# A change to a kernel

A Trainium2 kernel in raw Bass for eight cores. Each change is traced through the code before it is run; then its result is given, and at the end why.

## The inputs

From the reference program:

~~~python
D_MODEL = 1024
BATCH = 8
SEQ = 2048
DEPTH = 1
DEC_BATCH = 128
DEC_SEQ = 4
PAST_LEN = 16384
N_META = 16
POOL_WIDTH = D_MODEL
POOL_WINDOWS = (2, 4, 8, 16)
N_POOL_GROUPS = 4
POOL_GROUP = POOL_WIDTH // N_POOL_GROUPS
POOL_BUF = max(POOL_WINDOWS) - 1
MLSTM_WIDTH = 2 * D_MODEL
N_HEADS = 4
HEAD_DIM = MLSTM_WIDTH // N_HEADS
CHUNK = 64
EPS = 1e-6
N_IN = 2 * POOL_WIDTH + 5 * MLSTM_WIDTH + 2 * N_HEADS + 2 * D_MODEL
def setup_inputs(seed: int = 0) -> dict:
    key = jax.random.key(seed)
    ks = jax.random.split(key, 20)
    f32 = jnp.float32
    def nrm(k, shape, s):
        return jax.random.normal(k, shape, f32) * s
    f_bias = jnp.linspace(3.0, 6.0, N_HEADS, dtype=f32)
    gate_bias = jnp.concatenate([nrm(ks[9], (DEPTH, N_HEADS), 0.1),
                                 f_bias[None] + nrm(ks[10], (DEPTH, N_HEADS), 0.1)], axis=-1)
    return {
        'x_prompt': nrm(ks[0], (BATCH, SEQ, D_MODEL), 1.0),
        'x_sample': nrm(ks[1], (DEC_BATCH, DEC_SEQ, D_MODEL), 1.0),
        'state_pool': nrm(ks[2], (DEPTH, DEC_BATCH, POOL_BUF, POOL_WIDTH), 1.0),
        'state_C': nrm(ks[3], (DEPTH, DEC_BATCH, N_HEADS, HEAD_DIM, HEAD_DIM), HEAD_DIM ** -0.5),
        'state_n': nrm(ks[4], (DEPTH, DEC_BATCH, N_HEADS, HEAD_DIM), 1.0),
        'state_m': nrm(ks[5], (DEPTH, DEC_BATCH, N_HEADS), 1.0),
        'meta_tokens': nrm(ks[6], (N_META, D_MODEL), 1.0),
        'norm_g': 1.0 + nrm(ks[7], (DEPTH, D_MODEL), 0.02),
        'w_in': nrm(ks[8], (DEPTH, D_MODEL, N_IN), D_MODEL ** -0.5),
        'gate_bias': gate_bias,
        'w_pool': nrm(ks[11], (DEPTH, N_POOL_GROUPS, POOL_GROUP, POOL_GROUP), POOL_GROUP ** -0.5),
        'pool_scale': 1.0 + nrm(ks[12], (DEPTH, POOL_WIDTH), 0.02),
        'mh_norm_g': 1.0 + nrm(ks[13], (DEPTH, MLSTM_WIDTH), 0.02),
        'w_branch_pool': nrm(ks[14], (DEPTH, POOL_WIDTH, D_MODEL), POOL_WIDTH ** -0.5),
        'w_branch_mlstm': nrm(ks[15], (DEPTH, MLSTM_WIDTH, D_MODEL), MLSTM_WIDTH ** -0.5),
        'w_out': nrm(ks[16], (DEPTH, D_MODEL, D_MODEL), D_MODEL ** -0.5),
        'final_g': 1.0 + nrm(ks[17], (D_MODEL,), 0.02),
    }
~~~

## The kernel

This version passes the check below. Parts that the changes do not touch are left out, as marked.

~~~python
import math
import numpy as np
import concourse.bass as bass
import concourse.mybir as mybir
from concourse.bass_utils import run_bass_kernel_spmd
F32 = mybir.dt.float32
BF16 = mybir.dt.bfloat16
AF = mybir.ActivationFunctionType
ALU = mybir.AluOpType
AX = mybir.AxisListType
D = 1024
NIN = 14344
# ... lines 13 to 70 left out
def _struct_consts():
# ... lines 72 to 88 left out
    pf.add("ET", et)
# ... lines 90 to 92 left out
    pb.add("ET", et)
# ... lines 94 to 109 left out
def build():
# ... lines 111 to 166 left out
    wcol = keep("wcol", [128, 136])
# ... lines 168 to 214 left out
    kw = [keep("kw%d" % i, [128, 512], BF16) for i in range(2)]
# ... lines 216 to 225 left out
    vE = keep("vE", [128, 512], BF16)
# ... lines 227 to 230 left out
    vmeta = keep("vmeta", [128, 512], BF16)
# ... lines 232 to 264 left out
    def cfs(name):
        o, r, c = pf.off[name]
        return cf[0:r, o:o + c]
# ... lines 268 to 277 left out
        return (c - 1) % 4
    def quarters(ap):
        return ap.rearrange("p (r x) -> p r x", x=32)[:, :, 0:16]
    def sixteens(ap):
        return ap.rearrange("p (r x) -> p r x", x=16)
    blocks = []
    for j in range(2):
        blocks.append((("a", j), w_in, 0, C_A + 512 * j))
        blocks.append((("zp", j), w_in, 0, C_ZP + 512 * j))
    for h in range(NH):
        for what, c0 in (("q", C_Q), ("k", C_K), ("v", C_V), ("o", C_O), ("z", C_ZM)):
            blocks.append(((what, h), w_in, 0, c0 + 512 * h))
    for j in range(2):
        blocks.append((("gp", j), w_in, 0, C_GP + 512 * j))
        blocks.append((("bp", j), wbp, 0, 512 * j))
        blocks.append((("gm", j), w_in, 0, C_GM + 512 * j))
        blocks.append((("bm0", j), wbm, 0, 512 * j))
        blocks.append((("bm1", j), wbm, 1024, 512 * j))
    for j in range(2):
        blocks.append((("wo", j), wout, 0, 512 * j))
    NBLK = len(blocks)
    BI = {b[0]: i for i, b in enumerate(blocks)}
    pj_use = {}
    pj_free = []
    block_done = {}
    n_free = {"A": 0, "D": 0}
    def pj(key, eng, *used):
        pj_use[key] = len(pj_free)
        n_free[eng] += 1
        pj_free.append((eng, n_free[eng]))
        for b in used:
            block_done[b] = len(pj_free)
    tp_use = {}
    def tp(key):
        tp_use[key] = len(tp_use)
    def groups_after(t):
        return () if t == 0 or t % 4 else (0, 4) if t == 4 else (t,)
    def pj_pool(j, t):
        pj(("pool", j, t), "D")
        for g in groups_after(t):
            for dc in range(4):
                pj(("zp", j, g, dc), "A", ("zp", j))
                pj(("mix", j, g, dc), "D")
    GATE_ORDER = (4, 0, 1, 2, 3)
    for half in range(2):
        pj(("gb", half), "A")
    for t in range(19):
        if t < 17:
            tp(("x", t))
        if 1 <= t <= 17:
            pj(("a", 0, t - 1), "A", ("a", 0))
        if t >= 2:
            pj_pool(0, t - 2)
    for g in GATE_ORDER:
        pj(("gate", g), "A")
    for t in range(18):
        if t < 17:
            pj(("a", 1, t), "A", ("a", 1))
        if t > 0:
            pj_pool(1, t - 1)
    HEAD_FIRST = len(pj_free)
    n_pool = dict(n_free)
    for h in range(NH):
        pj(("q", h, 4, 0), "D", ("q", h))
        pj(("k", h, 0), "A", ("k", h))
        pj(("v", h, 0), "A", ("v", h))
        tp(("k", h, 0))
        pj(("o", h, 0), "A", ("o", h))
        if h > 0:
            tp(("y", h - 1, 16))
            tp(("y", h - 1, 0))
        pj(("z", h, 0), "A", ("z", h))
        for c in range(1, 17):
# ... lines 351 to 361 stand in the diff
    tp(("y", NH - 1, 0))
    P3_FIRST = len(pj_free)
    MERGE_ORDER = (0, 1, 2, 3, 4)
    OUT_ORDER = tuple(range(1, 17)) + (0,)
    def tiles_of(g):
        return (0,) if g == 4 else tuple(range(4 * g + 1, 4 * g + 5))
    def pj_merge(j, g):
        for dc in range(4):
            pj(("gp", j, g, dc), "A", ("gp", j))
            pj(("bp", j, g, dc), "D", ("bp", j))
        for dc in range(4):
            pj(("gm", j, g, dc), "A", ("gm", j))
            pj(("bm", j, g, dc), "D", ("bm0", j), ("bm1", j))
    for g in MERGE_ORDER:
        pj_merge(0, g)
    for i in range(6):
        if i < 5:
            pj_merge(1, MERGE_ORDER[i])
        if i > 0:
            for t in tiles_of(MERGE_ORDER[i - 1]):
                for j in range(2):
                    pj(("wo", t, j), "D", ("wo", j))
    BANKS = [PJ[0], PJ[1], CU[0], CU[1], NUM, SN]
    def bank_of(key):
        u = pj_use[key]
        if HEAD_FIRST <= u < P3_FIRST:
            return PJ[(u - HEAD_FIRST) % 2]
        return BANKS[(u if u < HEAD_FIRST else u - P3_FIRST) % 6]
    def pj_done(key):
        return pj_use[key] + 1
    def pj_read(key):
        return pj_free[pj_use[key]][1]
    def tp_done(key):
        return tp_use[key] + 1
    def cu_pos(h, c, dc):
        if dc >= 2:
            return 132 * h + 2 + 8 * c + dc - 2
        return 132 * h + dc if c == 0 else 132 * h + 8 * c + dc
    def cus_pos(h, c, dc):
        return 132 * h + 8 * c - 4 + dc
    def CH(h, c):
        return 16 * h + c
    def CE(h, c):
        return 17 * h + c + 1
    def sem(name):
        return nc.alloc_semaphore(name)
    cf_in, cb_in, id_in, vec_in, fg_in, ngr_in, rm_in, wg_in, wpl_in, smT_in, snT_in, hs_in = (
        sem(n + "_in") for n in ("cf", "cb", "id", "vec", "fg", "ngr", "rm", "wg", "wpl", "smT", "snT", "hs"))
    ring_in = [sem("ring_in%d" % i) for i in range(NSLOT)]
    x_in = [sem("x_in%d" % i) for i in range(3)]
    xr_in = [sem("xr_in%d" % i) for i in range(2)]
    yp_out = [sem("yp_out%d" % i) for i in range(3)]
    sC_in = [sem("sC_in%d" % i) for i in range(NSC)]
    C_out = [sem("C_out%d" % i) for i in range(NSC)]
    Cp_out = [sem("Cp_out%d" % i) for i in range(2)]
    ysp_out = [sem("ysp_out%d" % i) for i in range(2)]
    yspE_out, yTs_in, ypS_in, m_out, nTs_out, nTp_out, pools_copy, pools_out, poolp_out = (
        sem(n) for n in ("yspE_out", "yTs_in", "ypS_in", "m_out", "nTs_out", "nTp_out", "pools_copy", "pools_out", "poolp_out"))
    y_out = [sem("y_out%d" % i) for i in range(3)]
    pe_tp, pe_pj, pe_wcol, pe_decb, pe_S, pe_nd, pe_num, pe_snum, pe_cu = (
        sem("pe_" + n) for n in ("tp", "pj", "wcol", "decb", "S", "nd", "num", "snum", "cu"))
    act_sq, act_tp, act_pj, act_lf, act_dec, act_w, act_thr, act_GR, act_GRE, act_af, act_sqy, act_vm, act_vmeta, act_cb, act_ef = (
        sem("act_" + n) for n in ("sq", "tp", "pj", "lf", "dec", "w", "thr", "GR", "GRE", "af", "sqy", "vm", "vmeta", "cb", "ef"))
    dve_nfb, dve_xn, dve_dec, dve_w, dve_thr, dve_DM, dve_decb, dve_wcol, dve_nbS, dve_mnew, dve_mask, dve_cu, dve_nb, dve_den, dve_var, dve_varE, dve_yln, dve_ylnE = (
        sem("dve_" + n) for n in ("nfb", "xn", "dec", "w", "thr", "DM", "decb", "wcol", "nbS", "mnew", "mask", "cu", "nb", "den", "var", "varE", "yln", "ylnE"))
    dve_pj, dve_u, dve_y = (sem("dve_" + n) for n in ("pj", "u", "y"))
    pool_set, pool_wg, pool_QM, pool_rs, pool_G, pool_GE, pool_rstd, pool_rstdE, pool_cs, pool_ry = (
        sem("pool_" + n) for n in ("set", "wg", "QM", "rs", "G", "GE", "rstd", "rstdE", "cs", "ry"))
    def tensor_program(e):
        def bank(key):
            u = pj_use[key]
            first, n = (0, 6) if u < HEAD_FIRST else (HEAD_FIRST, 2) if u < P3_FIRST else (P3_FIRST, 6)
            if u - first >= n:
                eng, count = pj_free[u - n]
                if eng == "A":
                    e.wait_ge(act_pj, count)
# ... lines 438 to 447 left out
        def tokens(what, h, t):
            b = bank((what, h, t))
            w = weights((what, h))
            c0, c1 = cols(t)
            for kc in range(8):
                ins = e.matmul(out=b[:, :], lhsT=hnT[:, kc, c0:c1], rhs=w[:, kc, :], start=(kc == 0), stop=(kc == 7))
            ins.then_inc(pe_pj, 1)
# ... lines 455 to 476 left out
        def decays():
            e.wait_ge(cf_in, 16)
            e.wait_ge(dve_DM, 1)
            e.matmul(out=ST[:, 0:132], lhsT=cfs("ones4"), rhs=DM[:, :], start=True, stop=True).then_inc(pe_decb, 1)
        def columns():
# ... lines 482 to 484 left out
            for t in range(17):
                c0, c1 = cols(t)
                ins = e.matmul(out=ST[:, 256 + 8 * t:264 + 8 * t], lhsT=G3[0:36, c0:c1], rhs=cfs("sel"), start=True, stop=True)
# ... lines 488 to 492 left out
        def chunk_update(h, c, dc0):
            for dc in range(dc0, dc0 + 2):
                b = cu_bank(cu_pos(h, c, dc))
                if c == 0:
                    e.matmul(out=b[:, :], lhsT=kwE[:, dc * 128:(dc + 1) * 128], rhs=vmeta[:, :], start=True, stop=True).then_inc(pe_cu, 1)
                else:
                    e.matmul(out=b[:, :], lhsT=kw[c % 2][:, dc * 128:(dc + 1) * 128], rhs=vt[c % 2][:, :], start=True, stop=True).then_inc(pe_cu, 1)
        def sample_update(h, c, r0):
            e.wait_ge(act_vm, 4 * h + step_i(c) + 1)
            d0 = 128 * step_dc(c)
            for r in range(r0, r0 + 2):
                b = cu_bank(cus_pos(h, c, r))
                e.matmul(out=b[:, :], lhsT=kwE[32 * r:32 * r + 32, d0:d0 + 128], rhs=vm[step_i(c) % 2][32 * r:32 * r + 32, :], start=True, stop=True,
                         tile_position=(32 * r, 0)).then_inc(pe_cu, 1)
# ... lines 507 to 517 left out
        def k_transpose(h, c):
            tp_bank(("k", h, c))
            e.wait_ge(act_pj, pj_read(("k", h, c)))
            src = kwE if c == 0 else kw[c % 2]
# ... lines 522 to 524 left out
        def scores(h, c):
            e.wait_ge(act_tp, tp_done(("k", h, c)))
            if c == 0:
                e.wait_ge(dve_den, 17 * h)
                if h == 0:
                    e.wait_ge(dve_decb, 1)
                e.wait_ge(dve_pj, pj_read(("q", h, 4, 0)))
                for dc in range(4):
                    ins = e.matmul(out=ST[:, 0:128], lhsT=kTE[:, dc, :], rhs=qTE[:, dc, :], start=(dc == 0), stop=(dc == 3))
            else:
                e.wait_ge(dve_den, CE(h, c) - 1)
                q = qT[(c - 1) // 4 % 2]
                t0 = (c - 1) % 4 * 128
                for dc in range(4):
                    ins = e.matmul(out=ST[:, 0:128], lhsT=kT[:, dc, :], rhs=q[:, dc, t0:t0 + 128], start=(dc == 0), stop=(dc == 3))
            ins.then_inc(pe_S, 1)
        def mlstm(h, c):
            e.wait_ge(dve_mask, CE(h, c))
            q = qT[(c - 1) // 4 % 2]
            t0 = (c - 1) % 4 * 128
            for dc in range(4):
                e.matmul(out=ST[:, 130 + dc:131 + dc], lhsT=kw[c % 2][:, dc * 128:(dc + 1) * 128], rhs=ones_b[:, 0:1], start=True, stop=True)
            e.wait_ge(dve_nb, CE(h, c - 1))
            e.matmul(out=ST[:, 136:137], lhsT=SWT[:, :], rhs=ones_b[:, 0:1], start=True, stop=False)
            for dc in range(4):
                ins = e.matmul(out=ST[:, 136:137], lhsT=q[:, dc, t0:t0 + 128], rhs=nbP[:, 4 * h + dc:4 * h + dc + 1], start=False, stop=(dc == 3))
            ins.then_inc(pe_nd, 1)
            if CH(h, c) > 1:
                e.wait_ge(dve_yln, CH(h, c) - 1)
            e.matmul(out=NUM[:, :], lhsT=SWT[:, :], rhs=vt[c % 2][:, :], start=True, stop=False)
            for dc in range(4):
                e.wait_ge(act_cb, 4 * CH(h, c) - 3 + dc)
                ins = e.matmul(out=NUM[:, :], lhsT=q[:, dc, t0:t0 + 128], rhs=Cbf[:, dc, :], start=False, stop=(dc == 3))
            ins.then_inc(pe_num, 1)
        def mlstm_E(h):
            e.wait_ge(dve_mask, CE(h, 0))
            for dc in range(4):
                e.matmul(out=ST[:, 144 + 17 * dc:161 + 17 * dc], lhsT=kwE[:, dc * 128:(dc + 1) * 128], rhs=cbs("ET"), start=True, stop=True)
            e.matmul(out=ST[:, 136:137], lhsT=SWTE[:, :], rhs=ones_b[:, 0:1], start=True, stop=True)
            if h == 0:
                e.wait_ge(dve_nbS, 1)
            for dc in range(4):
                ins = e.matmul(out=ST[:, 216:232], lhsT=qTE[:, dc, :], rhs=nbS[:, 64 * h + 16 * dc:64 * h + 16 * dc + 16], start=(dc == 0), stop=(dc == 3))
            ins.then_inc(pe_nd, 1)
            if h > 0:
                e.wait_ge(dve_ylnE, h)
            e.matmul(out=SN[:, :], lhsT=SWTE[:, :], rhs=vE[:, :], start=True, stop=False)
        def sample_num(h, c):
            e.wait_ge(pool_cs, CH(h, c))
            for r in range(4):
                ins = e.matmul(out=SN[32 * r:32 * r + 32, :], lhsT=QM[:, step_dc(c), step_i(c), 32 * r:32 * r + 32], rhs=Csb[c % 2][:, r, :], start=False, stop=(c == 16),
                               tile_position=(0, 32 * r))
            ins.then_inc(pe_snum, 1)
        def head_tile_E(h):
            b = bank(("q", h, 4, 0))
            w = weights(("q", h))
            for fc in range(4):
                for kc in range(8):
                    ins = e.matmul(out=b[:, 128 * fc:128 * fc + 128], lhsT=w[:, kc, fc * 128:(fc + 1) * 128], rhs=hnT[:, kc, SEQ:SEQ + 128], start=(kc == 0), stop=(kc == 7))
            ins.then_inc(pe_pj, 1)
            tokens("k", h, 0)
            if h > 0:
                chunk_update(h - 1, 16, 2)
            tokens("v", h, 0)
            k_transpose(h, 0)
            tokens("o", h, 0)
            scores(h, 0)
            if h > 0:
                y_transpose(h - 1, 16)
            tokens("z", h, 0)
            if h > 0:
                y_transpose(h - 1, 0)
            mlstm_E(h)
            e.wait_ge(act_vmeta, h + 1)
            chunk_update(h, 0, 0)
        def head_chunk(h, c):
# ... lines 601 to 617 stand in the diff
        def pool_tile(j, t):
            b = bank(("pool", j, t))
            e.wait_ge(act_pj, pj_read(("a", j, t)))
            n = 64 if t == 0 else 128
            i = 17 * j + t
            for c4 in range(4):
                g = 2 * j + c4 // 2
                f0, f1 = c4 * 128, (c4 + 1) * 128
                o = b[:, c4 * n:(c4 + 1) * n]
                if t == 0:
                    e.matmul(out=o, lhsT=abf[i % 4][:, f0:f1], rhs=cbs("scur%d" % g), start=True, stop=False)
                    for k in range(2):
                        ins = e.matmul(out=o, lhsT=hs[k][:, 512 * j + f0:512 * j + f1], rhs=cbs("sh%d%d" % (k, g)), start=False, stop=(k == 1))
                else:
                    e.matmul(out=o, lhsT=abf[i % 4][:, f0:f1], rhs=cbs("cur%d" % g), start=True, stop=False)
                    if t == 1:
                        ins = e.matmul(out=o, lhsT=abf[(i - 1) % 4][:, f0:f1], rhs=cbs("meta%d" % g), start=False, stop=True)
                    else:
                        ins = e.matmul(out=o, lhsT=abf[(i - 1) % 4][:, f0:f1], rhs=cbs("prev%d" % g), start=False, stop=True)
            ins.then_inc(pe_pj, 1)
        def gain():
            e.wait_ge(ngr_in, 16)
            for half in range(2):
                e.matmul(out=bank(("gb", half))[:, :], lhsT=one_r[:, :], rhs=ngr[:, 512 * half:512 * half + 512], start=True, stop=True).then_inc(pe_pj, 1)
        def pool_group(j, t):
            g = 4 if t == 0 else t // 4 - 1
            n = 64 if g == 4 else 512
            p = pooled[(5 * j + t // 4) % 2]
            for dc in range(4):
                b = bank(("zp", j, t, dc))
                w = weights(("zp", j))
                for kc in range(8):
                    ins = e.matmul(out=shaped(b, g), lhsT=w[:, kc, dc * 128:(dc + 1) * 128], rhs=normed(kc, g), start=(kc == 0), stop=(kc == 7))
                ins.then_inc(pe_pj, 1)
                b = bank(("mix", j, t, dc))
                e.wait_ge(dve_pj, pj_read(("pool", j, t)))
                for cl in range(2):
                    ins = e.matmul(out=b[:, 0:n], lhsT=wpl[:, 2 * j + dc // 2, cl, (dc % 2) * 128:(dc % 2 + 1) * 128], rhs=p[:, dc // 2 * 2 + cl, 0:n], start=(cl == 0), stop=(cl == 1))
                ins.then_inc(pe_pj, 1)
        def pool_step(j, t):
            if j == 0 and t == 0:
                e.wait_ge(cb_in, 16)
                e.wait_ge(hs_in, 32)
            pool_tile(j, t)
            if j == 0 and t == 4:
                e.wait_ge(wpl_in, 16)
            for g in groups_after(t):
                pool_group(j, g)
        def pooling_first():
            for t in range(19):
                if t < 17:
                    x_transpose(t)
                if 1 <= t <= 17:
                    e.wait_ge(act_tp, tp_done(("x", t - 1)))
                    tokens("a", 0, t - 1)
                if t >= 2:
                    pool_step(0, t - 2)
        def pooling_second():
            e.wait_ge(pool_wg, 2)
            for g in GATE_ORDER:
                gates(g)
            for t in range(18):
                if t < 17:
                    tokens("a", 1, t)
                if t == 9:
                    decays()
                if t > 0:
                    pool_step(1, t - 1)
                if t == 9:
                    columns()
        def merge(j, i, g):
            n = 64 if g == 4 else 512
# ... lines 690 to 722 left out
        e.wait_ge(act_pj, n_pool["A"])
# ... lines 724 to 728 left out
        chunk_update(NH - 1, 16, 2)
        y_transpose(NH - 1, 16)
        y_transpose(NH - 1, 0)
        e.wait_ge(act_pj, pj_free[P3_FIRST - 1][1])
        e.wait_ge(dve_cu, 132 * NH)
        e.wait_ge(dve_ylnE, NH)
        for i, g in enumerate(MERGE_ORDER):
            merge(0, i, g)
        for i in range(6):
            if i < 5:
                merge(1, i, MERGE_ORDER[i])
            if i > 0:
                for t in tiles_of(MERGE_ORDER[i - 1]):
                    output(t)
    def scalar_program(e):
        def pj_evac(key, ins):
            ins.then_inc(act_pj, 1)
        def square(t):
            e.wait_ge(x_in[t % 3], 16 * (t // 3 + 1))
            if t > 0:
                e.wait_ge(act_sq, t)
            e.activation(out=sqd[:, :], in_=xt[t % 3][:, :], func=AF.Square, accum_out=ss[:, t:t + 1]).then_inc(act_sq, 1)
        def x_out(t):
            c0, c1 = cols(t)
            e.wait_ge(pe_tp, tp_done(("x", t)))
            e.activation(out=hnT[:, :, c0:c1], in_=TP[:, :].rearrange("p (c t) -> p c t", c=8), func=AF.Copy).then_inc(act_tp, 1)
        def gates(g):
            b = bank_of(("gate", g))
            n = 128 if g == 4 else 512
            c0 = 512 * g
            e.wait_ge(pe_pj, pj_done(("gate", g)))
            e.activation(out=igR[:, c0:c0 + n], in_=b[0:4, 0:n], func=AF.Identity, bias=vec[0:4, 32:33], scale=1.0)
            e.activation(out=lfR[:, c0:c0 + n], in_=b[32:36, 0:n], func=AF.Identity, bias=nfb[32:36, 0:1], scale=-1.0).then_inc(act_pj, 1)
        def gate_logs():
            e.wait_ge(act_pj, pj_read(("gate", 3)))
            e.activation(out=lfR[:, :], in_=lfR[:, :], func=AF.Exp).then_inc(act_ef, 1)
            e.wait_ge(act_ef, 1)
            e.activation(out=lfR[:, :], in_=lfR[:, :], func=AF.Ln, bias=1.0, scale=1.0).then_inc(act_lf, 1)
        def gate_exps():
            e.wait_ge(dve_dec, 1)
            e.activation(out=dec[:, :], in_=dec[:, :], func=AF.Exp).then_inc(act_dec, 1)
            e.wait_ge(dve_w, 1)
            e.activation(out=G3[0:4, :], in_=igR[:, :], func=AF.Exp, bias=LNK, scale=1.0).then_inc(act_w, 1)
            e.wait_ge(dve_thr, 1)
            e.activation(out=G3[32:36, :], in_=lfR[:, :], func=AF.Exp, bias=math.log(EPS), scale=2.0).then_inc(act_thr, 1)
        def copy_out(key, out, n=128, **kwargs):
            e.wait_ge(pe_pj, pj_done(key))
            b = bank_of(key)
            pj_evac(key, e.activation(out=out, in_=b[0:n, :], **kwargs))
        def k_out(h, c):
            e.wait_ge(pe_tp, tp_done(("k", h, c)))
            out = kTE if c == 0 else kT
            e.activation(out=out[:, :, :], in_=TP[:, 0:512].rearrange("p (c t) -> p c t", c=4), func=AF.Copy).then_inc(act_tp, 1)
        def y_out_T(h, c):
            if c == 0:
                if h > 0:
                    e.wait_ge(yspE_out, 16 * h)
            else:
                g = 4 * h + (c - 1) // 4
                t0 = (c - 1) % 4 * 128
                out = yTb[g % 2][:, :, t0:t0 + 128]
                if (c - 1) % 4 == 0 and g >= 2:
                    e.wait_ge(ysp_out[g % 2], 16 * (g // 2))
            e.wait_ge(pe_tp, tp_done(("y", h, c)))
            for mc in range(4):
                b = TP[:, 512 + mc * 128:640 + mc * 128]
                if c == 0:
                    ins = e.activation(out=sixteens(yTE[:, mc, :]), in_=quarters(b), func=AF.Copy, scale=hm[:, 4 * h + mc:4 * h + mc + 1])
                else:
                    ins = e.activation(out=out[:, mc, :], in_=b, func=AF.Copy, scale=hm[:, 4 * h + mc:4 * h + mc + 1])
            ins.then_inc(act_tp, 1)
        def head_tile_E(h):
            if h == 0:
                e.wait_ge(dve_wcol, 1)
            copy_out(("k", h, 0), kwE[:, :], func=AF.Copy, scale=wcol[:, h:h + 1])
# ... lines 804 to 809 stand in the diff
            copy_out(("o", h, 0), to[:, :], func=AF.Tanh, scale=0.5)
            if h > 0:
                y_out_T(h - 1, 16)
                e.wait_ge(act_GRE, h)
# ... lines 814 to 823 stand in the diff
        def mask_v(h, i):
            if 4 * h + i >= 2:
                p = 4 * h + i - 2
                e.wait_ge(pe_cu, cus_pos(p // 4, p % 4 * 4 + 4, 3) + 1)
            e.activation(out=vm[i % 2][:, :], in_=vE[:, :], func=AF.Copy, scale=cfs("EI")[:, i:i + 1]).then_inc(act_vm, 1)
        def cast(h, c, dc):
            e.wait_ge(dve_cu, cu_pos(h, c - 1, dc) + 1)
            if CH(h, c) > 1:
                e.wait_ge(pe_num, CH(h, c) - 1)
            e.activation(out=Cbf[:, dc, :], in_=Cst[h % 2][:, dc, :], func=AF.Copy, scale=decb[:, 4 * c + h:4 * c + h + 1]).then_inc(act_cb, 1)
        def gate_norm_E(h):
# ... lines 835 to 840 stand in the diff
                if 4 * h + g >= 2:
# ... lines 842 to 854 stand in the diff
            else:
                e.wait_ge(pool_G, CH(h, c) - 1)
            copy_out(("o", h, c), to[:, :], func=AF.Tanh, scale=0.5)
            if c > 1:
                y_out_T(h, c - 1)
            copy_out(("z", h, c), zs[:, :], func=AF.Silu)
            if c % 4 == 2 and c < 14:
                mask_v(h, c // 4 + 1)
            e.wait_ge(pool_G, CH(h, c))
            e.wait_ge(pool_rstd, CH(h, c))
            if c > 1:
                e.wait_ge(dve_yln, CH(h, c) - 1)
            elif h > 0:
                e.wait_ge(dve_ylnE, h)
            e.activation(out=GR[:, :], in_=zs[:, :], func=AF.Copy, scale=sm[:, 4:5]).then_inc(act_GR, 1)
        def pool_a(j, t):
            i = 17 * j + t
            key = ("a", j, t)
            if t in (0, 16):
                e.wait_ge(pe_pj, pj_done(key))
                if t == 16:
                    e.wait_ge(pools_out, 256 * (j + 1))
                elif j == 1:
                    e.wait_ge(poolp_out, 16)
                e.activation(out=af[:, :], in_=bank_of(key)[:, :], func=AF.Copy).then_inc(act_af, 1)
            if i >= 4:
                p = i - 3
                e.wait_ge(pe_pj, pj_done(("pool", p // 17, p % 17)))
            copy_out(key, abf[i % 4][:, :], func=AF.Copy)
        def pool_z(j, t):
            n = 64 if t == 0 else 512
            for dc in range(4):
                key = ("zp", j, t, dc)
                i = 20 * j + t + dc
                if i >= 2:
                    k = i - 2
                    e.wait_ge(dve_pj, pj_read(("mix", k // 20, k % 20 // 4 * 4, k % 4)))
                e.wait_ge(pe_pj, pj_done(key))
                pj_evac(key, e.activation(out=szp[i % 2][:, 0:n], in_=bank_of(key)[:, 0:n], func=AF.Silu))
        def pooling_first():
            square(0)
            for half in range(2):
                copy_out(("gb", half), gb[:, 512 * half:512 * half + 512], func=AF.Copy)
            for t in range(19):
                if t < 16:
                    square(t + 1)
                if t < 17:
                    x_out(t)
                if 1 <= t <= 17:
                    pool_a(0, t - 1)
                if t >= 2:
                    for g in groups_after(t - 2):
                        pool_z(0, g)
        def pooling_second():
            for g in GATE_ORDER:
                gates(g)
            for t in range(18):
                if t == 1:
                    gate_logs()
                if t == 5:
                    gate_exps()
                if t < 17:
                    pool_a(1, t)
                if t > 0:
                    for g in groups_after(t - 1):
                        pool_z(1, g)
        def merge(j, i, g):
            n = 64 if g == 4 else 512
            for half in range(2):
                for dc in range(4):
                    u = 8 * (5 * j + i) + 4 * half + dc
                    if u >= 2:
                        v = u - 2
                        e.wait_ge(dve_pj, pj_read((("bp", "bm")[v // 4 % 2], v // 40, MERGE_ORDER[v % 40 // 8], v % 4)))
                    key = (("gp", "gm")[half], j, g, dc)
                    e.wait_ge(pe_pj, pj_done(key))
                    pj_evac(key, e.activation(out=tg[u % 2][:, 0:n], in_=bank_of(key)[:, 0:n], func=AF.Tanh, scale=0.5))
        def output(i, t):
            n = 64 if t == 0 else 128
            e.wait_ge(dve_pj, pj_read(("wo", t, 1)))
# ... lines 935 to 958 left out
    def vector_program(e):
# ... lines 960 to 1008 left out
        def gate_decays():
            e.wait_ge(cf_in, 16)
            e.wait_ge(act_dec, 1)
            e.tensor_tensor(out=DM[:, :].rearrange("p (c h) -> p c h", h=4), in0=dec[:, :].unsqueeze(2).to_broadcast([4, 33, 4]),
                            in1=cfs("I4").unsqueeze(1).to_broadcast([4, 33, 4]), op=ALU.mult).then_inc(dve_DM, 1)
        def gate_columns():
# ... lines 1015 to 1017 left out
            e.tensor_copy(out=wcol[:, :], in_=ST[:, 256:392]).then_inc(dve_wcol, 1)
# ... lines 1019 to 1027 left out
        def chunk_state(h, c, dc0):
# ... lines 1029 to 1036 left out
            for dc in range(dc0, dc0 + 2):
                n = cu_pos(h, c, dc)
                if c > 0:
                    e.wait_ge(act_cb, 4 * CH(h, c) - 3 + dc)
                e.wait_ge(pe_cu, n + 1)
# ... lines 1042 to 1046 left out
        def sample_state(h, c, r0):
            cst = Css[(CH(h, c) - 1) % NSC]
            e.wait_ge(pool_cs, CH(h, c))
            for r in range(r0, r0 + 2):
                n = cus_pos(h, c, r)
                e.wait_ge(pe_cu, n + 1)
# ... lines 1053 to 1078 left out
        def head_tile_E(h):
# ... lines 1080 to 1093 left out
            e.tensor_tensor(out=SWTE[:, :], in0=ST[:, 0:128], in1=cfs("maskS"), op=ALU.mult).then_inc(dve_mask, 1)
# ... lines 1095 to 1099 left out
            e.tensor_tensor(out=qd[:, :], in0=ST[:, 216:232], in1=cfs("ET")[:, 0:16], op=ALU.mult).then_inc(*own.up())
# ... lines 1101 to 1108 left out
            e.scalar_tensor_tensor(out=sm[:, 8:9], in0=sm[:, 12:13], scalar=sm[:, 12:13], in1=wcol[:, 4 + h:5 + h], op0=ALU.mult, op1=ALU.max).then_inc(*own.up())
            e.wait_ge(act_pj, pj_read(("v", h, 0)))
            chunk_state(h, 0, 0)
        def head_chunk(h, c):
# ... lines 1113 to 1117 left out
            e.tensor_tensor(out=SWT[:, :], in0=ST[:, 0:128], in1=cfs("maskP"), op=ALU.mult).then_inc(dve_mask, 1)
# ... lines 1119 to 1130 left out
            e.scalar_tensor_tensor(out=sm[:, 2:3], in0=sm[:, 0:1], scalar=sm[:, 0:1], in1=wcol[:, 8 * c + 4 + h:8 * c + 5 + h], op0=ALU.mult, op1=ALU.max).then_inc(*own.up())
# ... lines 1132 to 1138 left out
        def pool_out(j, t):
# ... lines 1140 to 1145 left out
            for g in groups_after(t):
                w = 64 if g == 0 else 512
                for dc in range(4):
# ... lines 1149 to 1152 left out
                    e.wait_ge(act_pj, pj_read(("zp", j, g, dc)))
# ... lines 1154 to 1174 left out
        def merge(j, i, g):
            n = 64 if g == 4 else 512
            for dc in range(4):
                key = ("bp", j, g, dc)
                e.wait_ge(act_pj, pj_read(("gp", j, g, dc)))
# ... lines 1180 to 1182 left out
            for dc in range(5):
                if dc < 4:
                    key = ("bm", j, g, dc)
                    e.wait_ge(act_pj, pj_read(("gm", j, g, dc)))
# ... lines 1187 to 1189 left out
                    e.scalar_tensor_tensor(out=t2[dc % 2][:, 0:n], in0=tg[dc % 2][:, 0:n], scalar=1.0, in1=bank_of(key)[:, 0:n], op0=ALU.add, op1=ALU.mult).then_inc(dve_pj, 1)
                if dc > 0:
                    e.wait_ge(dve_pj, pj_read(("bm", j, g, dc - 1)))
                    e.tensor_tensor(out=uT[:, 4 * j + dc - 1, 512 * g:512 * g + n], in0=t1[dc - 1][:, 0:n], in1=t2[(dc - 1) % 2][:, 0:n], op=ALU.add).then_inc(dve_u, 1)
        def output(i, t):
            n = 64 if t == 0 else 128
            e.wait_ge(xr_in[i % 2], 16 * (i // 2 + 1))
            if i >= 3:
                e.wait_ge(y_out[i % 3], 16 * (i // 3))
            for j in range(2):
                key = ("wo", t, j)
                e.wait_ge(pe_pj, pj_done(key))
                e.scalar_tensor_tensor(out=xo[i % 3][0:n, 512 * j:512 * j + 512], in0=bank_of(key)[0:n, :], scalar=0.5, in1=xr[i % 2][0:n, 512 * j:512 * j + 512],
                                       op0=ALU.mult, op1=ALU.add).then_inc(dve_pj, 1)
        def final_norm(i, t):
            n = 64 if t == 0 else 128
            e.wait_ge(pool_ry, i + 1)
            e.scalar_tensor_tensor(out=xo[i % 3][0:n, :], in0=xo[i % 3][0:n, :], scalar=rs[0:n, t:t + 1], in1=fg[0:n, :], op0=ALU.mult, op1=ALU.mult).then_inc(dve_y, 1)
        e.wait_ge(vec_in, 16)
        e.tensor_scalar(out=nfb[:], in0=vec[:, 33:34], scalar1=-1.0, scalar2=None, op0=ALU.mult).then_inc(dve_nfb, 1)
        e.tensor_scalar(out=hm[:], in0=vec[:, 16:32], scalar1=0.5, scalar2=None, op0=ALU.mult).then_inc(dve_nfb, 1)
        e.wait_ge(pool_set, N_SET)
        e.wait_ge(act_pj, pj_read(("gb", 1)))
        pooling_first()
        pooling_second()
        for h in range(NH):
            head_tile_E(h)
            for c in range(1, 17):
                head_chunk(h, c)
        head_tail(NH - 1)
        e.wait_ge(ysp_out[1], 16 * 8)
        e.wait_ge(yspE_out, 16 * NH)
        e.wait_ge(Cp_out[1], 32)
        for i, g in enumerate(MERGE_ORDER):
            merge(0, i, g)
        e.wait_ge(fg_in, 16)
        for k in range(6):
            if k < 5:
                merge(1, k, MERGE_ORDER[k])
            if k > 0:
                tiles = tiles_of(MERGE_ORDER[k - 1])
                for t in tiles:
                    output(OUT_ORDER.index(t), t)
                    if t != tiles[0]:
                        final_norm(OUT_ORDER.index(t) - 1, t - 1)
                final_norm(OUT_ORDER.index(tiles[-1]), tiles[-1])
    def gpsimd_program(e):
        own = Seq(nc, "pool_own")
        def load(l):
            _, t, r0, c0 = blocks[l]
            if l >= NSLOT:
                e.wait_ge(pe_pj, block_done[blocks[l - NSLOT][0]])
            e.dma_start(out=ring[l % NSLOT][:], in_=t[r0:r0 + 1024, c0:c0 + 512].rearrange("(kc p) c -> p kc c", p=128)).then_inc(ring_in[l % NSLOT], 16)
        def root(t, n, done):
            e.tensor_scalar(out=rs[0:n, t:t + 1], in0=ss[0:n, t:t + 1], scalar1=1.0 / D, scalar2=EPS, op0=ALU.mult, op1=ALU.add).then_inc(*own.up())
            e.wait_ge(own.sem, own.n)
            e.tensor_tensor(out=rs[0:n, t:t + 1], in0=rs[0:n, t:t + 1], in1=negh[0:n, :], op=ALU.pow).then_inc(done, 1)
        def sample_cast(h, c):
            i = CH(h, c) - 1
            e.wait_ge(sC_in[i % NSC], 16 * (i // NSC + 1))
            if i >= 2:
                e.wait_ge(pe_snum, i - 1)
            e.tensor_copy(out=Csb[c % 2][:, :, :], in_=Css[i % NSC][:, :, :]).then_inc(pool_cs, 1)
        def head_tile_E(h):
            if h > 0:
                e.wait_ge(dve_varE, h)
                e.tensor_tensor(out=sm[:, 10:11], in0=sm[:, 9:10], in1=negh[:, :], op=ALU.pow).then_inc(pool_rstdE, 1)
            e.wait_ge(act_pj, pj_read(("o", h, 0)))
            e.tensor_scalar(out=to[:, :], in0=to[:, :], scalar1=1.0, scalar2=None, op0=ALU.add).then_inc(*own.up())
            e.wait_ge(own.sem, own.n)
            e.wait_ge(act_pj, pj_read(("z", h, 0)))
            e.tensor_tensor(out=GE[:, :], in0=to[:, :], in1=GE[:, :], op=ALU.mult).then_inc(pool_GE, 1)
# ... lines 1262 to 1274 stand in the diff
                sample_cast(h, c + 1)
            if c == 14:
                load(5 * h + 12)
            if c == 16:
                load(5 * h + 15)
                load(5 * h + 16)
        def output(i, t):
            e.wait_ge(act_sqy, i + 1)
            root(t, 64 if t == 0 else 128, pool_ry)
        e.memset(negh[:], -0.5).then_inc(pool_set, 1)
        e.memset(mprev[:, 0:1], 0.0).then_inc(pool_set, 1)
        e.memset(wg[:], 0.0).then_inc(pool_set, 1)
        e.memset(G3[:], 0.0).then_inc(pool_set, 1)
        e.memset(one_r[:], 1.0).then_inc(pool_set, 1)
        e.wait_ge(pool_set, N_SET)
        o_id = pb.off["ident"][0]
        e.dma_start(out=cb[:, o_id:o_id + 128], in_=cbd[:, o_id:o_id + 128]).then_inc(id_in, 16)
        load(0)
        for i in range(2):
            e.dma_start(out=hs[i][:], in_=spool[120 * i:120 * (i + 1), :]).then_inc(hs_in, 16)
        e.dma_start(out=cb[:, 0:o_id], in_=cbd[:, 0:o_id]).then_inc(cb_in, 16)
        e.dma_start(out=wpl[:], in_=w_pool.ap().rearrange("g (cl c) d -> c g cl d", c=128)).then_inc(wpl_in, 16)
        load(1)
        for t in range(17):
            e.wait_ge(act_sq, t + 1)
            root(t, 128, pool_rs)
            if t == 3:
                e.dma_start(out=wgs[:], in_=w_in[:, C_I:C_I + 8].rearrange("(kc p) c -> p kc c", p=128)).then_inc(wg_in, 16)
            if t in (7, 9, 11, 13, 15, 16):
                load(2 + (7, 9, 11, 13, 15, 16).index(t))
            if t == 12:
                e.wait_ge(wg_in, 16)
                e.tensor_copy(out=wg[:, :, 0:4], in_=wgs[:, :, 0:4]).then_inc(pool_wg, 1)
                e.tensor_copy(out=wg[:, :, 32:36], in_=wgs[:, :, 4:8]).then_inc(pool_wg, 1)
        e.wait_ge(dve_xn, 17)
        e.memset(QM[:], 0.0).then_inc(pool_QM, 1)
        for l in range(8, 12):
            load(l)
        e.wait_ge(dve_wcol, 1)
        e.wait_ge(dve_decb, 1)
        for h in range(NH):
            head_tile_E(h)
            for c in range(1, 17):
                head_chunk(h, c)
        e.wait_ge(dve_varE, NH)
        e.tensor_tensor(out=sm[:, 10:11], in0=sm[:, 9:10], in1=negh[:, :], op=ALU.pow).then_inc(pool_rstdE, 1)
        for l in range(5 * NH + 12, NBLK):
            load(l)
        for i, t in enumerate(OUT_ORDER):
            output(i, t)
    def sync_program(e):
        def x_tile(t):
            if t >= 3:
                e.wait_ge(dve_xn, t - 2)
            if t == 0:
                e.dma_start(out=xt[0][:, :], in_=xe[:, :]).then_inc(x_in[0], 16)
            else:
                e.dma_start(out=xt[t % 3][:, :], in_=xp[128 * (t - 1):128 * t, :]).then_inc(x_in[t % 3], 16)
        def state_rows(state, h, c):
            d0 = 128 * step_dc(c)
            return state.ap().rearrange("(r i) h d v -> i h d r v", i=4)[step_i(c), h, d0:d0 + 128]
        def state_in(i):
            h, c = i // 16, i % 16 + 1
            if i >= NSC:
                e.wait_ge(C_out[i % NSC], 16 * (i // NSC))
            e.dma_start(out=Css[i % NSC][:], in_=state_rows(sC, h, c)).then_inc(sC_in[i % NSC], 16)
        def state_out(h, c):
            i = CH(h, c) - 1
            e.wait_ge(dve_cu, cus_pos(h, c, 3) + 1)
            e.dma_start(out=state_rows(C_s, h, c), in_=Css[i % NSC][:]).then_inc(C_out[i % NSC], 16)
        def y_spill(h, g):
            k = 4 * h + g
            e.wait_ge(act_tp, tp_done(("y", h, 4 * g + 4)))
            e.dma_start(out=ysp[g, h], in_=yTb[k % 2][:]).then_inc(ysp_out[k % 2], 16)
        def head_out(h):
            y_spill(h, 3)
            e.wait_ge(dve_cu, cu_pos(h, 16, 3) + 1)
# ... lines 1352 to 1381 left out
        def yp_spill(j, t):
            for half in range(2):
                k = 10 * j + 2 * (t // 4) + half
                e.wait_ge(dve_pj, pj_read(("mix", j, t, 2 * half + 1)))
# ... lines 1386 to 1396 left out
        def x_again(i):
            t = OUT_ORDER[i]
            if i >= 2:
                e.wait_ge(dve_pj, pj_read(("wo", OUT_ORDER[i - 2], 1)))
# ... lines 1401 to 1551 left out
~~~

## The check

Each version is built for the chip and then run in the instruction-level simulator with its race detector on. The run must end, and the outputs must be finite and agree with the reference within bounds. A version can fail by a data race, a semaphore race, a deadlock, NaN or inf, wrong values, a read of memory that it has not written, or a refusal by the build. The simulator fills memory that was never written with NaN and refuses most reads of bytes that still belong to an earlier tile.

## Change 1, to the kernel above

~~~diff
--- before.py
+++ after.py
@@ -351,11 +351,14 @@
             if c % 4 == 1:
                 for fc in range(4):
                     pj(("q", h, c // 4, fc), "A", ("q", h))
-            pj(("k", h, c), "A", ("k", h))
+            if c < 16:
+                pj(("k", h, c), "A", ("k", h))
             pj(("v", h, c), "A", ("v", h))
             tp(("k", h, c))
             if c > 1:
                 tp(("y", h, c - 1))
+            if c == 15:
+                pj(("k", h, 16), "A", ("k", h))
             pj(("o", h, c), "A", ("o", h))
             pj(("z", h, c), "A", ("z", h))
     tp(("y", NH - 1, 16))
@@ -601,17 +604,20 @@
             if c % 4 == 1:
                 for fc in range(4):
                     features("q", h, c // 4, fc)
-            tokens("k", h, c)
-            chunk_update(h, c - 1, 2)
+            if c < 16:
+                tokens("k", h, c)
             tokens("v", h, c)
             k_transpose(h, c)
+            chunk_update(h, c - 1, 2)
+            if c == 15:
+                tokens("k", h, 16)
+            tokens("o", h, c)
             sample_update(h, c, 0)
-            tokens("o", h, c)
             scores(h, c)
             if c > 1:
                 y_transpose(h, c - 1)
+            tokens("z", h, c)
             sample_update(h, c, 2)
-            tokens("z", h, c)
             mlstm(h, c)
             sample_num(h, c)
             chunk_update(h, c, 0)
@@ -804,6 +810,9 @@
             copy_out(("v", h, 0), vE[:, :], func=AF.Copy)
             k_out(h, 0)
             if h > 0:
+                e.wait_ge(pe_cu, cu_pos(h - 1, 0, 3) + 1)
+            e.activation(out=vmeta[:, :], in_=vE[:, :], func=AF.Copy, scale=cfs("ET")[:, 16:17]).then_inc(act_vmeta, 1)
+            if h > 0:
                 gate_norm_E(h - 1)
             if h > 0:
                 e.wait_ge(pool_G, CH(h - 1, 16))
@@ -814,10 +823,6 @@
             copy_out(("z", h, 0), GE[:, :], func=AF.Silu)
             if h > 0:
                 y_out_T(h - 1, 0)
-            e.wait_ge(act_pj, pj_read(("v", h, 0)))
-            if h > 0:
-                e.wait_ge(pe_cu, cu_pos(h - 1, 0, 3) + 1)
-            e.activation(out=vmeta[:, :], in_=vE[:, :], func=AF.Copy, scale=cfs("ET")[:, 16:17]).then_inc(act_vmeta, 1)
             mask_v(h, 0)
             cast(h, 1, 0)
             cast(h, 1, 1)
@@ -835,6 +840,8 @@
             e.wait_ge(pool_rstdE, h + 1)
             e.wait_ge(dve_yln, CH(h, 16))
             e.activation(out=GR[:, :], in_=GE[:, :], func=AF.Copy, scale=sm[:, 10:11]).then_inc(act_GRE, 1)
+        def keys(h, c):
+            copy_out(("k", h, c), kw[c % 2][:, :], func=AF.Copy, scale=wcol[:, 8 * c + h:8 * c + h + 1])
         def head_chunk(h, c):
             if c % 4 == 1:
                 g = c // 4
@@ -842,13 +849,17 @@
                     e.wait_ge(pe_num, 4 * (4 * h + g - 1))
                 for fc in range(4):
                     copy_out(("q", h, g, fc), qT[g % 2][:, fc, :], func=AF.Copy)
-            copy_out(("k", h, c), kw[c % 2][:, :], func=AF.Copy, scale=wcol[:, 8 * c + h:8 * c + h + 1])
+            if c < 16:
+                keys(h, c)
             if c > 1:
                 cast(h, c, 0)
                 cast(h, c, 1)
             copy_out(("v", h, c), vt[c % 2][:, :], func=AF.Copy)
+            k_out(h, c)
+            if c == 15:
+                e.wait_ge(pe_cu, cu_pos(h, 14, 3) + 1)
+                keys(h, 16)
             cast(h, c, 2)
-            k_out(h, c)
             cast(h, c, 3)
             if c == 1:
                 e.wait_ge(pool_GE, h + 1)
@@ -1262,13 +1273,14 @@
             sample_cast(h, 1)
         def head_chunk(h, c):
             if c == 16:
-                load(5 * h + 13)
                 load(5 * h + 14)
             e.wait_ge(act_pj, pj_read(("o", h, c)))
             e.tensor_scalar(out=to[:, :], in0=to[:, :], scalar1=1.0, scalar2=None, op0=ALU.add).then_inc(*own.up())
             e.wait_ge(own.sem, own.n)
             e.wait_ge(act_pj, pj_read(("z", h, c)))
             e.tensor_tensor(out=zs[:, :], in0=to[:, :], in1=zs[:, :], op=ALU.mult).then_inc(pool_G, 1)
+            if c == 15:
+                load(5 * h + 13)
             e.wait_ge(dve_var, CH(h, c))
             e.tensor_tensor(out=sm[:, 4:5], in0=sm[:, 1:2], in1=negh[:, :], op=ALU.pow).then_inc(pool_rstd, 1)
             if c < 16:
~~~

### Trace

1. The diff, hunk by hunk.
 - Plan: ("k",h,16) moves from chunk 16 to chunk 15, after v; this touches `pj_use`, `block_done` and the PJ banks.
 - PE `head_chunk`: k 16 is issued in chunk 15, `chunk_update(h, c - 1, 2)` goes after `k_transpose`, o goes before `sample_update(h, c, 0)`, and z before `sample_update(h, c, 2)`. This touches PJ and CU banks, `pe_pj` and `pe_cu`.
 - ACT `head_tile_E`: the vmeta activation moves up behind `k_out(h, 0)`. At its old place it had a wait on `act_pj` for v; that wait is deleted. It touches vE, vmeta and `act_vmeta`.
 - ACT `keys`: a new helper. `keys(h, 16)` runs in chunk 15 behind a wait on `pe_cu`; `k_out` goes before the casts of dc 2. It touches kw[0], kT and Cbf.
 - Pool: `load(5*h+13)` moves from the start of chunk 16 into chunk 15.

2. Plan against issue order. The plan for c=15 is k15, v15, k16, o15, z15. PE issues `tokens("k", 15)`, v, transpose, update, `tokens("k", h, 16)`, o, z. ACT runs `keys(15)`, v, `k_out`, `keys(16)`, o, z. For c=16 the plan is v, o, z, and both engines skip k. For c=1 four q precede k on both. The TP plan is k(c), then y(c-1), as PE and ACT do it. Counts and banks agree.

3. PJ banks around chunk 15. The two banks alternate, so k16 waits for the read of k15, o15 for v15, z15 for k16, and v16 for o15. Could z15 wait for ever on `keys(16)`? ACT needs `pe_cu >= cu_pos(h,14,3)+1`, which is 132h+116. The update of chunk 14 with dc 2 and 3 stands on PE before k16, so it does not lie behind z15. It needs CU banks freed by DVE, whose chunk 14 state waits for `act_cb` from casts of chunk 14, all issued on ACT in chunk 14. No cycle appears in the printed lines; the body of `cu_bank` is left out.

4. Order of `pe_cu`. `cu_pos(h,c-1,2)` is 132h+8c-6, `cus_pos(h,c,0)` is 8c-4, `cus_pos(h,c,3)` is 8c-1, and `cu_pos(h,c,0)` is 8c. PE still issues the update's second half, samples 0-1, samples 2-3, then the new update's first half. Only matmuls of other kinds moved between them, so every number keeps its place.

5. Does `keys(16)` overwrite kw[0] while chunk 14 still reads it? Readers are `k_transpose(h,14)`, `mlstm(h,14)` and the updates of chunk 14. The last is dc 3 of the update in PE chunk 15, and ACT waits for exactly that one. The Trainium skill's tensor engine page says matmuls start and complete in program order, so the earlier readers are finished too. `k_transpose(h,16)` waits `act_pj` for `pj_read(("k", h, 16))`. Closed.

6. kw and vt for ordinary chunks. `keys(c)` writes kw[c%2] after `pe_pj` of k(c), which PE issues after `chunk_update(h,c-2,2)` in chunk c-1. v(c) writes vt[c%2] behind the same order. kw[(c-1)%2] and vt[(c-1)%2] are the ones the delayed update of c-1 reads, and they are the other slot. Closed.

7. `k_out` before `cast(h, c, 2)`. kT is last read by `scores(h, c-1)`, which is before `k_transpose(h, c)` on PE, and `k_out` waits for that transpose. PE's update does not wait for the casts of dc 2 in the same chunk; the casts wait for `dve_cu` of `cu_pos(h,c-1,dc)`, fed by the update. The direction is one way. Closed.

8. The load. Block 5h+13 takes the slot of block 5h+5, which is ("k", h), since four pool blocks stand first and q is 5h+4. `block_done` is then the number of k16, before o15 and z15. Pool reaches the load after its read of z15, so the wait is already met and the old weights are finished with. Closed.

9. The vmeta activation. The lines are now
 `copy_out(("v", h, 0), vE[:, :], func=AF.Copy)`, `k_out(h, 0)`, then for h > 0 a wait on `pe_cu`, then `e.activation(out=vmeta[:, :], in_=vE[:, :], ...)`.
 The copy writes vE and increments `act_pj`; vmeta reads all of vE on the same engine. The question is what orders that read behind the completed write. The diff removed `e.wait_ge(act_pj, pj_read(("v", h, 0)))` and put nothing in its place.

10. Indirect orders, tried one at a time for h=0. `k_out` waits `pe_tp` for the k transpose. On PE that transpose follows `tokens("v", 0, 0)` and waits only `act_pj` for ("k",0,0), the copy before v's. `tokens("v")` itself waits on the bank used by q, freed by DVE. So nothing PE has done by the transpose depends on the copy of v being finished. The left-out lines 522-524 follow this wait, and TP's previous user is a transpose of x; a TP wait does not name act_pj of v. The first PE step that waits for the v copy's own count on `act_pj` is the bank wait of `tokens("z", 0, 0)`, two uses after v, and vmeta now precedes ACT's copies of o and z.

11. For h=1 the extra wait is `pe_cu >= cu_pos(0,0,3)+1`, which is 4: matmuls of head 0, long done. It covers the overwrite of vmeta and says nothing of vE. All four heads lack the edge.

12. At the old place, ACT had passed the copy of z, whose matmul had waited for v, and the explicit wait as well; both covers are gone at the new place. `mask_v(h, 0)` still reads vE after z, so that reader stays ordered.

13. Does being on one engine suffice? The Trainium skill's PSUM page calls the ScalarE queue strict FIFO, which fixes starts and not that a write has landed. Its VectorE page reports, on trn2, a ScalarE accumulator output read stale by the next op with no semaphore, though it also says one intervening DVE op removes that. Here `k_out` lies between, so silicon may well return the right bytes; the skill does not state that as an order for ScalarE. The kernel's own lines carry a semaphore for each such pair: `act_ef` between Exp and Ln on lfR, `act_sq` between two writes of sqd, and `act_pj` of gate 3 before the Exp. A detector that counts only semaphore edges reports the write and read of vE.

14. Remaining places: vmeta's consumer still has `e.wait_ge(act_vmeta, h + 1)`, and `cfs("ET")[:, 16:17]` is the operand the same activation used before, so nothing new is read unwritten. The new activation operands are otherwise legal and unchanged.

15. Weighing. Plan, banks, kw reuse, loads and `pe_cu` all close. One fault remains: vmeta reads vE with no wait on the copy that fills it, met first in head 0, on every schedule an unordered pair. The forecast is a data race on vE between two ScalarE instructions; values may still be right, since the queue is in order and `k_out` separates them.

Verdict before the run: it fails with a data race (chance of passing: 12 in 100).

### Result

The version failed with a data race.

~~~text
RaceCondition: Single-core race (core 0)
READ(vE_125) without proper synchronization with prior op WRITE(vE_125) which is Activation instruction #131, but this READ is only synchronized with Activation instructions through #130.
Prior Instruction I-12036 : ACT Activation out=[dt.bfloat16@vE_125_set:[[512, 128], [1, 512]]] in=[dt.float32@PJ0_set:[[512, 128], [1, 512]], 0, 1, 0] func=ActivationFunctionType.Copy  update:S[act_pj]++1
Current Instruction I-12039 : ACT Activation out=[dt.bfloat16@vmeta_131_set:[[512, 128], [1, 512]]] in=[dt.bfloat16@vE_125_set:[[512, 128], [1, 512]], 0, dt.float32@cf_t_52_set+412:[[417, 128], [1, 1]], 0] func=ActivationFunctionType.Copy  update:S[act_vmeta]++1
~~~

## Trying a fix

Steps 9 and 10 found this fault. I-12036 is the copy of v into vE and increments act_pj; I-12039 is the vmeta activation that reads vE, synchronized only through Activation instruction #130, one short of #131, the copy. A repair can supply the deleted act_pj wait for ("v", h, 0) before that read, at its new place.

~~~diff
--- before.py
+++ after.py
@@ -812,4 +812,5 @@
             if h > 0:
                 e.wait_ge(pe_cu, cu_pos(h - 1, 0, 3) + 1)
+            e.wait_ge(act_pj, pj_read(("v", h, 0)))
             e.activation(out=vmeta[:, :], in_=vE[:, :], func=AF.Copy, scale=cfs("ET")[:, 16:17]).then_inc(act_vmeta, 1)
             if h > 0:
~~~

The wait names the count that the copy of v itself posts, so the read of vE follows the completed write in all four heads. ScalarE issues that copy earlier, so no deadlock arises from the wait. mask_v(h, 0) stays covered as well. The remaining risk is a second race hidden behind the first, in the moved keys(h, 16), the reordered updates or left-out lines such as cu_bank; the trace closed the printed ones. Chance of passing: 84 in 100.

The patched version passed the check.

The run confirms that the one wait removes the reported race and that no further fault shows in this check; the patched version was not run on a chip. The patch cures the fault: it asks for exactly the count of the v copy, in every head. It keeps the early vmeta place and the rest of the change. No other printed place needs the same mending.

## Why change 1 failed

On ScalarE, a read of what an earlier ScalarE instruction wrote needs a semaphore path from that write or an explicit drain, even on one engine; the message shows this for vE. Before the change the explicit wait supplied that path, and so did the z copy ahead of the read, since z's matmul reuses v's bank.

Whether a chip would read stale bytes is unclear: the Trainium skill's VectorE page reports stale same-engine reads, but for adjacent ops, and here `k_out` intervenes.

The trace in hindsight. The forecast was right. Steps 9 and 10 decided it: the deleted wait, and the finding that the k transpose waits only for the evacuation before v's.

Recounted: 132h+116 for `cu_pos(h,14,3)+1`, 4 for head 1's `pe_cu` wait, and z two bank uses after v all hold.

Step 3 leaned on the unprinted body of `cu_bank`, step 8 on the unprinted `NSLOT`, and step 10 on the unprinted body of `tp_bank` and the end of `k_transpose`. The first result settles step 10's doubt: nothing there orders v. The patched version keeps the rest of the change, so the check raised nothing against the closures of steps 2 to 8. Step 13's doubt about silicon stays open.

To carry over. When an instruction is moved earlier on its own engine and a wait goes with it, list what it reads and find, for each buffer, a semaphore path from the write that fills it or an explicit drain; a wait met in between counts only if its chain includes that write, not the evacuation before it.
